# A change to a kernel

A Trainium2 kernel in raw Bass. Each change is traced through the code before it is run; then its result is given, and at the end why.

## The inputs

From the reference program:

~~~python
D_MODEL = 1024
BATCH = 1
SEQ = 256
DEPTH = 1
FOX_HEADS = 8
FOX_HEAD_DIM = 64
FOX_WIDTH = FOX_HEADS * FOX_HEAD_DIM
RET_HEADS = 4
RET_HEAD_DIM = 128
RET_WIDTH = RET_HEADS * RET_HEAD_DIM
MIX_WIDTH = FOX_WIDTH + RET_WIDTH
D_FF = 4 * D_MODEL
Q_BLOCK = 128
RET_CHUNK = 128
ROPE_BASE = 10000.0
EPS = 1e-6
N_MOD = 6
IN_COLS = 4 * FOX_WIDTH + FOX_HEADS + 4 * RET_WIDTH
DEPTH_2 = 2
NSA_HEADS = 8
NSA_KV_GROUPS = 2
NSA_HPG = NSA_HEADS // NSA_KV_GROUPS
NSA_HEAD_DIM = 64
NSA_WIDTH = NSA_HEADS * NSA_HEAD_DIM
NSA_KV_WIDTH = NSA_KV_GROUPS * NSA_HEAD_DIM
NSA_N_KV = 6
CMP_BLOCK = 32
CMP_STRIDE = 16
SEL_BLOCK = 64
SEL_TOP_N = 16
WINDOW = 512
NSA_QBLOCK = 64
POOL_WINDOWS = (2, 4, 8, 16)
POOL_GROUPS = len(POOL_WINDOWS)
POOL_WIDTH = D_MODEL - NSA_WIDTH
POOL_GROUP_DIM = POOL_WIDTH // POOL_GROUPS
A_IN = NSA_WIDTH + NSA_N_KV * NSA_KV_WIDTH + 3 * NSA_HEADS + POOL_WIDTH
GLA_HEADS = 4
GLA_KEY_WIDTH = D_MODEL // 2
GLA_VAL_WIDTH = D_MODEL
GLA_GATE_RANK = 16
def setup_inputs(seed=0):
    out = dict(first_inputs(seed))
    for name, value in second_inputs(seed + 1).items():
        if name != "x":
            out[name + "_2"] = value
    return out
def setup_inputs(seed=0):
    import zlib
    import numpy as np
    out = dict(_drawn_inputs(seed))
    spreads = {}
    factors = {'q_norm_gain': 8.0,
     'k_norm_gain': 8.0,
     'fox_out_gain': 8.0,
     'ret_out_gain': 7.239,
     'a_cmp_pos_2': 7.672,
     'a_cmp_b1_2': 54.69,
     'c_gate_b_2': 5.543}
    for name, (base, spread) in spreads.items():
        noise = np.random.default_rng([zlib.crc32(name.encode()), seed]).standard_normal(out[name].shape)
        drawn = base * np.exp(spread * noise) if base else spread * noise
        out[name] = __import__('jax').numpy.asarray(drawn.astype(out[name].dtype))
    for name, factor in factors.items():
        out[name] = (out[name] * factor).astype(out[name].dtype)
    return out
~~~

## The kernel

This version passes the check below. Parts that the changes do not touch are left out, as marked.

~~~python
from contextlib import ExitStack
import concourse.bass as bass
from concourse import mybir
F32 = mybir.dt.float32
F32R = mybir.dt.float32r
BF16 = mybir.dt.bfloat16
ACT = mybir.ActivationFunctionType
ALU = mybir.AluOpType
AX = mybir.AxisListType.X
P = 128
D = 1024
S = 256
NT = S // P
KC = D // P
# ... lines 15 to 20 left out
RAW = 6
SPL = 6
LEAD = 3
BLK = 4
KPT = 2
# ... lines 26 to 30 left out
W_IN = [0, 512, 1024, 1536, 2056, 2568, 3080, 3592]
# ... lines 32 to 35 left out
T_IN = 0
T_OUT = T_IN + BLK * len(W_IN)
T_MLP0 = T_OUT + 2 * BLK
T_AIN = T_MLP0 + MLP_TILES
T_AOUT = T_AIN + BLK * len(A_IN)
T_MLP1 = T_AOUT + 2 * BLK
T_CIN = T_MLP1 + MLP_TILES
# ... lines 43 to 57 stand in the diff
    return seq
RAW_SEQ = raw_plan()
W_AT = [r for r, (kind, n) in enumerate(RAW_SEQ) if kind == "w"]
ADA_AT = [r for r, (kind, n) in enumerate(RAW_SEQ) if kind == "ada"]
def raw_of(s):
# ... lines 63 to 70 stand in the diff
C_SBUF = C_MIX + 512
C_TRC, C_SUF, C_IND, C_CAU = C_MIX, C_MIX + 128, C_MIX + 256, C_MIX + 258
C_GLA = 386
# ... lines 74 to 76 left out
def constants():
# ... lines 78 to 83 left out
    c[:, C_TRI:C_TRI + P] = s <= t
    c[:, C_TRI + P:C_TRI + 2 * P] = 1.0
# ... lines 86 to 118 left out
def block_program(nc, dram, out):
    with ExitStack() as ctx:
        def sb(name, shape, dt=F32):
            return ctx.enter_context(nc.sbuf_tensor(name, shape, dt))
        def sem(name):
            return ctx.enter_context(nc.semaphore(name))
# ... lines 125 to 128 left out
        hT_hi = sb("hT_hi", [P, KC, S], F32R)
        hT_lo = sb("hT_lo", [P, KC, S], F32R)
        acc = sb("acc", [P, 6 * D])
        rows = sb("rows", [P, 2, D])
        proj = sb("proj", [P, NT, 3072])
        qT = sb("qT", [P, 2 * D])
# ... lines 135 to 140 left out
        cst = sb("cst", [P, C_SBUF])
# ... lines 142 to 147 left out
        cvec = sb("cvec", [P, 4, KC])
# ... lines 149 to 155 left out
        rstd = sb("rstd", [P, 80])
# ... lines 157 to 166 left out
        PJ = ctx.enter_context(nc.psum_tensor("PJ", [P, 4, 512], F32))
        AT = ctx.enter_context(nc.psum_tensor("AT", [P, 4, 512], F32))
# ... lines 169 to 171 left out
        raw_done = sem("raw_done")
        w_used = sem("w_used")
# ... lines 174 to 177 left out
        acc_zero, ld_bada, ld_bada2 = sem("acc_zero"), sem("ld_bada"), sem("ld_bada2")
        exp_c = sem("exp_c")
        cast_done = sem("cast_done")
        mod_mm, mod_row = sem("mod_mm"), sem("mod_row")
# ... lines 182 to 184 left out
        src_ready = sem("src_ready")
        tr_done, hThi_done, hTlo_done = sem("tr_done"), sem("hThi_done"), sem("hTlo_done")
# ... lines 187 to 212 left out
        def bank(pb, t):
            return PJ[:, 2 * (pb % 2) + t, :]
        B_IN, B_OUT = 0, 8
# ... lines 216 to 227 left out
        S_N1, S_FQ, S_FK, S_FO, S_RO, S_N2, S_LN, S_GO = 0, 2, 18, 34, 50, 58, 62, 70
# ... lines 229 to 232 left out
        NSA_O = (3, 0)
        PV_DONE = [(2, 6), (14, 18)]
        def rows_of(t):
# ... lines 236 to 242 stand in the diff
                return AT[:, 2 * j + t, :]
            return AT[:, 2 * t + j, :]
        u4 = lambda a: a[:, :, :].rearrange("p a (b s) -> p (a b) s", b=2)
        def split_dst(n, j):
            if n in (1, 7) and j == 0:
                return u4(uhi), u4(ulo)
            return hT_hi[:, 4 * j:4 * j + 4, :], hT_lo[:, 4 * j:4 * j + 4, :]
# ... lines 250 to 253 left out
        raw_slot = lambda r: raw[:, r % RAW, :]
        block = ctx.enter_context(nc.Block())
        @block.sync
        def _(sp):
            def fetch(r, src, view=None):
                if r >= RAW:
                    sp.wait_ge(raw_done, r - RAW + 1)
                dst = raw_slot(r)
                sp.dma_start(dst if view is None else view(dst), src).then_inc(raw_full[r % RAW], 16)
            def fetch_w(s, src, view=None):
                fetch(raw_of(s), src, view)
                r = raw_of(s) + 1
                while r < len(RAW_SEQ) and RAW_SEQ[r][0] == "ada":
                    fetch_ada(r)
# ... lines 268 to 276 stand in the diff
            def fetch_block(w, s0, col, n=512):
                for i in range(BLK):
                    fetch_w(s0 + i, *proj_tile(w, i * KPT * P, col, n))
            def fetch_out(w, s0, row0):
                q = 0
                for half in range(2):
                    for h in range(2):
                        for i in range(2):
                            fetch_w(s0 + q, *proj_tile(w, (row0 + 512 * half) % D + i * KPT * P, 512 * h))
                            q += 1
            w1_view = lambda d: d.rearrange("p (k n) -> p k n", k=4)
            def fetch_mlp(w1, w2, s0):
                at = lambda v, n: bass.ds(v, n) if not isinstance(v, int) else slice(v, v + n)
                def up(j, half):
                    src = w1[half * 512:(half + 1) * 512, at(j * FFB, FFB)]
# ... lines 292 to 296 left out
                for k, f in enumerate([up(0, 0), up(0, 1), up(1, 0), up(1, 1), down(0, 0), down(0, 1), up(2, 0), up(2, 1)]):
                    fetch_w(s0 + k, *f)
                with sp.Fori(0, TURNS) as i:
                    for q in range(TURN):
                        for k, (src, view) in enumerate(steps(i * TURN + q)):
                            r = raw_of(s0 + 8 + 4 * q + k)
                            sp.wait_ge(raw_done, i * (4 * TURN) + (r - RAW + 1))
                            dst = raw_slot(r)
                            sp.dma_start(dst if view is None else view(dst), src).then_inc(raw_full[r % RAW], 16)
# ... lines 306 to 314 stand in the diff
            for b, (col, n) in enumerate(A_IN):
                fetch_block(dram["a_w_in_2"][0], T_AIN + BLK * b, col, n)
            fetch_out(dram["a_w_out_2"][0], T_AOUT, 512)
            fetch_mlp(dram["mlp_w1_2"][0], dram["mlp_w2_2"][0], T_MLP1)
            for b, col in enumerate(C_IN):
                fetch_block(dram["c_w_in_2"][0], T_CIN + BLK * b, col)
            fetch_out(dram["c_w_out_2"][0], T_COUT, 0)
            fetch_mlp(dram["mlp_w1_2"][1], dram["mlp_w2_2"][1], T_MLP2)
            for t in range(NT):
                for j in range(2):
                    sp.wait_ge(src_ready, units(9) + 2 * t + j + 1)
# ... lines 326 to 329 left out
        def _(pool):
# ... lines 331 to 338 left out
            nc.gpsimd.memset(acc[:, 0:2 * D], 0.0).then_inc(acc_zero, 1)
            pool.wait_ge(acc_zero, 1)
            pool.dma_start(acc[0:1, 0:2 * D], dram["b_ada"][:, 0:2 * D]).then_inc(ld_bada, 16)
            nc.gpsimd.memset(acc[:, 2 * D:], 0.0).then_inc(acc_zero, 1)
            pool.wait_ge(acc_zero, 2)
            pool.dma_start(acc[0:1, 2 * D:], dram["b_ada"][:, 2 * D:]).then_inc(ld_bada2, 16)
# ... lines 345 to 350 left out
            pool.wait_ge(tr_done, units(1))
            pool.wait_ge(acc_zero, 4)
            nc.gpsimd.memset(qT[64:P, :], 0.0).then_inc(acc_zero, 1)
            pool.wait_ge(acc_zero, 5)
            pool.dma_start(qT[64:72, :], dram["sel_c"]).then_inc(ld_sel, 16)
# ... lines 356 to 363 left out
            pool.wait_ge(src_ready, units(2))
            pool.dma_start(tab[:, :], dram["bands_c"]).then_inc(ld_tab, 16)
            def load_ln(n):
                g, b = (("ln1_g_2", "ln1_b_2"), ("ln2_g_2", "ln2_b_2"))[n % 2]
                bcast(rows[:, 0, :], dram[g][n // 2]).then_inc(ld_row, 16)
                bcast(rows[:, 1, :], dram[b][n // 2]).then_inc(ld_row, 16)
# ... lines 370 to 372 left out
            pool.wait_ge(src_ready, units(4))
# ... lines 374 to 381 left out
            bcast(acc[:, GB:GB + 512], dram["c_gate_b_2"][0]).then_inc(ld_gla, 16)
            bcast(acc[:, NG:NG + 256], dram["c_norm_g_2"][0]).then_inc(ld_gla, 16)
            pool.dma_start(acc[0:16, GW2:GW2 + 512], dram["c_gate_w2_2"][0]).then_inc(ld_gla, 16)
            pool.dma_start(cst[:, C_MIX:C_MIX + C_GLA], dram["const_c"][:, C_SBUF:]).then_inc(ld_gla, 16)
# ... lines 386 to 389 left out
            pool.wait_ge(src_ready, units(6))
# ... lines 391 to 393 left out
            pool.wait_ge(src_ready, units(7))
# ... lines 395 to 399 left out
            pool.wait_ge(src_ready, units(9))
# ... lines 401 to 404 left out
        def _(act):
            order = [0]
            def link(ins):
                order[0] += 1
                ins.then_inc(aseq, 1)
                act.wait_ge(aseq, order[0])
            nxt = [0]
            def hi_to(s1):
                while nxt[0] <= s1:
                    s = nxt[0]
                    r = raw_of(s)
                    act.wait_ge(raw_full[r % RAW], 16 * (r // RAW + 1))
                    if s >= SPL:
                        act.wait_ge(w_used, s - SPL + 1)
                    nc.scalar.activation(whi[:, s % SPL, :], raw_slot(r), ACT.Copy).then_inc(hi_done, 1)
                    nxt[0] += 1
# ... lines 421 to 425 left out
            def quarter_hi(n, q):
                t, j = QUARTERS[n][q]
                act.wait_ge(tr_done, units(n) + q + 1)
                if n in T_LAST and in_hT(n, j):
                    act.wait_ge(w_used, T_LAST[n])
                nc.scalar.activation(split_dst(n, j)[0][:, :, rows_of(t)],
                                     tr_bank(n, t, j).rearrange("p (c s) -> p c s", c=4),
                                     ACT.Copy).then_inc(hThi_done, 1)
            def mod_row_out(n):
                for j in range(2):
                    act.wait_ge(mod_mm, 2 * n + 2)
# ... lines 437 to 451 left out
            def mlp(m, s0):
                j0 = m * MLP_STEPS
                def hi(k, i):
                    s, r = s0 + k, raw_of(s0 + k)
                    act.wait_ge(raw_full[r % RAW], i * (4 * TURN // RAW * 16) + 16 * (r // RAW + 1))
                    act.wait_ge(w_used, i * (4 * TURN) + (s - SPL + 1))
                    nc.scalar.activation(whi[:, s % SPL, :], raw_slot(r), ACT.Copy).then_inc(hi_done, 1)
                def relu(j, i=None):
# ... lines 460 to 462 left out
                    act.wait_ge(w_used, at(used, 4 * TURN))
# ... lines 464 to 470 left out
                for t in range(NT):
# ... lines 472 to 475 left out
                    else:
                        act.wait_ge(w_used, s0 + 2)
# ... lines 478 to 491 left out
                hi_to(s0 + MLP_TILES - 1)
                relu(MLP_STEPS - 1)
            act.dma_start(cvec[:, 0, :], dram["c"].rearrange("a (k p) -> p (a k)", p=P),
# ... lines 495 to 497 left out
            act.dma_start(cst[:, 0:C_MIX], dram["const_c"][:, 0:C_MIX]).then_inc(ld_cst, 16)
            act.wait_ge(ld_c, 16)
            nc.scalar.activation(cvec[:, 1, :], cvec[:, 0, :], ACT.Exp, scale=-1.0).then_inc(exp_c, 1)
            act.wait_ge(ld_x, 16 * NT)
            for t in range(NT):
                nc.scalar.activation(kT[:, t * D:(t + 1) * D], x[:, t, :], ACT.Square,
                                     accum_out=stat[:, S_N1 + t:S_N1 + t + 1]).then_inc(sq_done, 1)
# ... lines 505 to 511 stand in the diff
            act.dma_start(qkgain[:, 0:1], dram["q_norm_gain"].rearrange("a d -> d a"),
# ... lines 513 to 522 stand in the diff
            act.dma_start(cst[:, C_MIX:], dram["const_c"][:, C_MIX:C_SBUF]).then_inc(ld_cst, 16)
            act.dma_start(fgain, dram["fox_out_gain"].rearrange("a h d -> a (h d)").broadcast_to(
                [P, 512])).then_inc(ld_sm, 16)
# ... lines 526 to 535 left out
                          allow_slow_non_contiguous=True).then_inc(ld_sm, 16)
            def ff_logs():
                act.wait_ge(ff_abs, 1)
# ... lines 539 to 545 stand in the diff
                    nc.scalar.activation(sc[:, t, :], bank(b, t), ACT.Square).then_inc(sq_done, 1)
            def minus_cum():
                act.wait_ge(cum_mm, 1)
# ... lines 549 to 552 left out
            def heads_out(f):
                t, j = (f // 2) % 2, f % 2
                act.wait_ge(hd_tr, f + 1)
                if f == 0:
                    act.wait_ge(cast_done, 3)
                dst = (qT if f < 4 else kT)[0:64, :].rearrange("d (h s) -> d h s", h=8)
                gain = qkgain[:, 2:3] if f < 4 else qkgain[:, 1:2]
                nc.scalar.activation(dst[:, 4 * j:4 * j + 4, rows_of(t)],
                                     AT[0:64, 2 + f % 2, :].rearrange("d (h s) -> d h s", h=4), ACT.Copy,
                                     scale=gain).then_inc(hd_done, 1)
            def block_out(pb, s_end, col, n=512, scale=1.0):
                act.wait_ge(w_used, s_end)
# ... lines 565 to 582 left out
            def turned_out(f):
                t = f % 2
                act.wait_ge(src_ready, units(1) + 2)
                act.wait_ge(rt_tr, f + 1)
                nc.scalar.activation(rows[:, f // 2, :].rearrange("d (h s) -> d h s", h=4)[:, :, rows_of(t)],
# ... lines 588 to 591 left out
                act.wait_ge(sc_free, 6 + t)
                nc.scalar.activation(sc[:, 0, :], AT[:, 2 + t, :], ACT.Square).then_inc(sq_done, 1)
            def gates_ln(b, col):
# ... lines 595 to 603 stand in the diff
                15: [lambda: exps(4), lambda: gates_ln(3, OG)], 16: [lambda: exps(5)],
                17: [lambda: gate_sig(0, proj[:, 0, OG:OG + 512]), lambda: gate_sig(1, proj[:, 1, OG:OG + 512])],
                18: [lambda: fox_squares(1)],
                21: [lambda: turned_out(0), lambda: turned_out(1)],
                22: [lambda: quarter_hi(1, 0), lambda: quarter_hi(1, 1), lambda: mod_row_out(2)],
                25: [lambda: turned_out(2), lambda: turned_out(3)],
                27: [lambda: block_out(6, T_IN + 28, RV)],
# ... lines 611 to 614 left out
            tiles(T_OUT, T_OUT + 4, {
                0: [lambda: gate_sig(2, proj[:, 0, RG:RG + 512]), lambda: gate_sig(3, proj[:, 1, RG:RG + 512])],
                1: [lambda: mod_row_out(4)], 2: [lambda: quarter_hi(1, 2), lambda: quarter_hi(1, 3)],
# ... lines 618 to 667 left out
            def u_out():
                act.wait_ge(w_used, T_AIN + 16)
                for t in range(NT):
                    nc.scalar.activation(proj[:, t, N_U:N_U + 512], bank(B_AIN + 3, t), ACT.Copy).then_inc(bank_free[1], 1)
# ... lines 672 to 681 left out
            def nsa_hi(t):
                act.wait_ge(at_pv, PV_DONE[1][t])
                act.wait_ge(cv_mm, 1)
                act.wait_ge(w_used, T_AOUT)
# ... lines 686 to 750 left out
            def r_ln(j):
                act.wait_ge(w_used, T_CIN + 20 + 4 * j)
# ... lines 753 to 767 left out
            tiles(T_COUT, T_COUT + 4, {
                0: [lambda: r_sig(1)], 2: [lambda: quarter_hi(7, 2), lambda: quarter_hi(7, 3)],
            })
            hi_to(T_MLP2 + 1)
            for q in range(4):
                quarter_hi(8, q)
                hi_to(T_MLP2 + 3) if q == 1 else None
            mlp(2, T_MLP2)
        @block.vector
        def _(dve):
            order = [0]
            def link(ins):
                order[0] += 1
# ... lines 781 to 792 stand in the diff
                    if kind == "w":
                        dve.wait_ge(hi_done, n + 1)
                        tt(wlo[:, n % SPL, :], raw_slot(r), whi[:, n % SPL, :].bitcast(F32),
                           ALU.subtract).then_inc(raw_done, 1)
                    else:
# ... lines 798 to 805 stand in the diff
                    lo_to(s + LEAD)
                    for step in after.get(s - s0, ()):
                        step()
            def quarter_lo(n, q):
                t, j = QUARTERS[n][q]
                dve.wait_ge(hThi_done, units(n) + q + 1)
                hi, lo = split_dst(n, j)
                tt(lo[:, :, rows_of(t)], tr_bank(n, t, j).rearrange("p (c s) -> p c s", c=4),
                   hi[:, :, rows_of(t)].bitcast(F32), ALU.subtract).then_inc(hTlo_done, 1)
            asked = [0]
            def rstd_wait():
                asked[0] += 1
                dve.wait_ge(rstd_ready, asked[0])
            def variance(col, n, width, eps=EPS):
                ts(stat[:, col:col + n], stat[:, col:col + n], 1.0 / width, eps, ALU.mult, ALU.add).then_inc(var_ready, 1)
            mod = lambda i: acc[:, i * D:(i + 1) * D]
            half = lambda j: slice(512 * j, 512 * (j + 1))
            def product_wait(pb, t, h, s_end):
                if t == 0:
                    dve.wait_ge(prod_done, 2 * PROD[pb] + h + 1)
                else:
                    dve.wait_ge(w_used, s_end[h])
# ... lines 828 to 835 left out
            def ln_half(n, pb, t, h, s_end):
                product_wait(pb, t, h, s_end)
                xs = x[:, t, half(h)]
                stt(xs, xs, ALPHA, bank(pb + h, t), ALU.mult, ALU.add).then_inc(bank_free[(pb + h) % 2], 1)
                dve.wait_ge(bank_free[(pb + h) % 2], 2 * ((pb + h) // 2) + t + 1)
                link(nc.vector.bn_stats(bn[:, t, 6 * h:6 * h + 6], xs))
            def ln_end(n, t, between=None):
                c = S_LN + 2 * n + t
                link(nc.vector.bn_aggr(bn[:, t, 12:14], bn[:, t, 0:12].rearrange("p (a b) -> p a b", a=2)))
                ts(stat[:, c:c + 1], bn[:, t, 13:14], LN_EPS, None, ALU.add).then_inc(var_ready, 1)
                dve.wait_ge(ld_row, 32 * (n + 1))
                for j in range(2):
                    xs = x[:, t, half(j)]
                    link(stt(xs, xs, bn[:, t, 12:13], rows[:, 0, half(j)], ALU.subtract, ALU.mult))
                    rstd_wait() if j == 0 else None
                    stt(xs, xs, rstd[:, c:c + 1], rows[:, 1, half(j)], ALU.mult, ALU.add).then_inc(src_ready, 1)
# ... lines 852 to 862 left out
            def gate_min(k, z, e):
                dve.wait_ge(gt_ln, k + 1)
                return stt(e, z, 0.0, e, ALU.min, ALU.subtract).then_inc(gt_min, 1)
            def mlp(m, s0):
                j0 = m * MLP_STEPS
                def lo(k, i):
                    s, r = s0 + k, raw_of(s0 + k)
                    dve.wait_ge(hi_done, i * (4 * TURN) + (s + 1))
                    tt(wlo[:, s % SPL, :], raw_slot(r), whi[:, s % SPL, :].bitcast(F32), ALU.subtract)\
                        .then_inc(raw_done, 1)
# ... lines 873 to 888 left out
                lo_to(s0 + 7)
# ... lines 890 to 895 left out
                nxt[0] = raw_of(s0 + MLP_TILES - 8)
                lo_to(s0 + MLP_TILES - 5)
                square(MLP_STEPS - 2)
                lo_to(s0 + MLP_TILES - 1)
                square(MLP_STEPS - 1)
            dve.wait_ge(exp_c, 1)
            link(ts(cvec[:, 1, :], cvec[:, 1, :], 1.0, None, ALU.add))
# ... lines 903 to 932 stand in the diff
            def ff_start():
                dve.wait_ge(ff_mm, 1)
                lf2 = lambda k: lf[:, k, :].rearrange("p (t h) -> p t h", t=NT)
                link(tt(lf2(0), AT[:, 0, 0:16].rearrange("p (t h) -> p t h", t=NT),
                        bfor[:, :].unsqueeze(1).broadcast_to([P, NT, 8]), ALU.add))
                stt(lf[:, 1, :], lf[:, 0, :], -1.0, lf[:, 0, :], ALU.mult, ALU.max).then_inc(ff_abs, 1)
            def ff_end():
                dve.wait_ge(ff_ln, 1)
                stt(lf[:, 4, :], lf[:, 0, :], 0.0, lf[:, 3, :], ALU.min, ALU.subtract).then_inc(ff_done, 1)
            def head_norm(b, col, sq0):
                for t in range(NT):
                    c = col + 8 * t
                    dve.wait_ge(sq_done, sq0 + t + 1)
                    ins = nc.vector.tensor_reduce(stat[:, c:c + 8], heads8(sc[:, t, :]), AX, ALU.add)
                    ins.then_inc(sc_free, 1)
                    dve.wait_ge(sc_free, 2 * b + t + 1)
                    variance(c, 8, 64)
                for t in range(NT):
                    c = col + 8 * t
                    rstd_wait()
                    tt(heads8(proj[:, t, FQ + 512 * b:FQ + 512 * (b + 1)]), heads8(bank(b, t)),
                       wide(rstd[:, c:c + 8], 64), ALU.mult).then_inc(qk_norm, 1)
                    dve.wait_ge(qk_norm, 2 * b + t + 1)
                    dve.nop().then_inc(bank_free[b % 2], 1)
            def cum_rows():
# ... lines 958 to 986 left out
            def fox_final(t):
                rstd_wait()
# ... lines 989 to 993 left out
                tt(o, o, proj[:, t, OG:OG + 512], ALU.mult).then_inc(src_ready, 1)
# ... lines 995 to 999 left out
            def rotate(b, dst, k):
                dve.wait_ge(w_used, T_IN + BLK * (b + 1))
# ... lines 1002 to 1021 left out
            def ret_norm():
# ... lines 1023 to 1025 left out
                for t in range(NT):
                    rstd_wait()
                    link(tt(proj[:, t, FK:FK + 512].rearrange("p (h d) -> p h d", h=4),
                            AT[:, 2 + t, :].rearrange("p (h d) -> p h d", h=4),
                            wide(rstd[:, S_RO + 4 * t:S_RO + 4 * t + 4], P), ALU.mult))
                    link(tt(proj[:, t, FK:FK + 512], proj[:, t, FK:FK + 512], rgain, ALU.mult))
            def ret_gates():
                for t in range(NT):
                    o = proj[:, t, FK:FK + 512]
                    gate_min(2 + t, bank(7, t), proj[:, t, RG:RG + 512])
                    tt(o, o, bank(7, t), ALU.mult).then_inc(bank_free[1], 1)
            def ret_final():
                for t in range(NT):
                    o = proj[:, t, FK:FK + 512]
                    dve.wait_ge(bank_free[1], 2 * 3 + t + 1)
# ... lines 1041 to 1048 stand in the diff
                     lambda: squares_summed(7, S_FO, 8, 64, 5)],
                15: [lambda: probs_out(3), lambda: maxima(4), out_gates],
                16: [lambda: probs_out(4), lambda: maxima(5), lambda: fox_final(0)],
# ... lines 1052 to 1061 left out
            lo_to(T_MLP0 + 1)
# ... lines 1063 to 1069 left out
            def norm2_end(t, between=None):
# ... lines 1071 to 1075 left out
                rstd_wait()
                dve.wait_ge(mod_row, 6)
                for j in range(2):
                    h = qT[:, t * D + 512 * j:t * D + 512 * (j + 1)]
                    stt(h, h, rstd[:, c:c + 1], mod(3)[:, half(j)], ALU.mult, ALU.add).then_inc(src_ready, 1)
# ... lines 1081 to 1092 left out
            for t in range(NT):
                for h in range(2):
                    add_gated(B_MLP0, t, h, (T_AIN, T_AIN), mod(5)).then_inc(src_ready, 1)
# ... lines 1096 to 1123 left out
            def compressed_out():
                dve.wait_ge(c2_mm, 1)
                nc.vector.tensor_copy(gel[:, 0, 0:30], AT[0:64, 0, 64:94]).then_inc(c2_done, 1)
                tt(proj[0:HC, 0, VCB:VCB + 512].rearrange("r (h d) -> r h d", h=8),
                   AT[0:HC, 0, 96:160].unsqueeze(1).broadcast_to([HC, 8, 64]),
                   cst[0:HC, C_HM:C_HM + 8].unsqueeze(2).broadcast_to([HC, 8, 64]), ALU.mult).then_inc(c2_done, 1)
# ... lines 1130 to 1165 left out
            def nsa_lo(t):
                dve.wait_ge(on_hi, t + 1)
                tt(hT_lo[:, 0:4, rows_of(t)], AT[:, NSA_O[t], :].rearrange("p (c s) -> p c s", c=4),
                   hT_hi[:, 0:4, rows_of(t)].bitcast(F32), ALU.subtract).then_inc(on_lo, 1)
# ... lines 1170 to 1212 left out
            def gla_abs():
                for t in range(NT):
                    dve.wait_ge(z_mm, t + 1)
                    link(tt(la(t), AT[:, 2 + t, :], acc[:, GB:GB + 512], ALU.add))
                    stt(prT[:, t, :], la(t), -1.0, la(t), ALU.mult, ALU.max).then_inc(z_abs, 1)
            def gla_log():
                for t in range(NT):
                    dve.wait_ge(z_ln, t + 1)
                    stt(la(t), la(t), 0.0, prT[:, t, :], ALU.min, ALU.subtract).then_inc(loga_done, 1)
# ... lines 1222 to 1229 left out
            def gla_causal():
                for t in range(NT):
                    dve.wait_ge(ga_mm, t + 1)
                    tt(prT[:, t, :].rearrange("p (h s) -> p h s", h=4),
                       AT[:, 2 + t, :].rearrange("p (h s) -> p h s", h=4),
                       cst[:, C_CAU:C_CAU + P].unsqueeze(1).broadcast_to([P, 4, P]), ALU.mult).then_inc(ga_done, 1)
# ... lines 1236 to 1249 left out
            def gla_norm(t):
# ... lines 1251 to 1257 left out
                rstd_wait()
# ... lines 1259 to 1266 left out
            def r_logit(j):
                for t in range(NT):
                    o = proj[:, t, half(j)]
                    tt(o, o, bank(B_CIN + 4 + j, t), ALU.mult).then_inc(bank_free[j], 1)
            def r_final(j):
                for t in range(NT):
# ... lines 1273 to 1275 left out
                    tt(o, o, r_at(j, t), ALU.mult).then_inc(src_ready, 1)
# ... lines 1277 to 1294 left out
        def _(pe):
            mm = nc.tensor.matmul
            def transposes(n, q, src, waits=()):
                t, j = QUARTERS[n][q]
                pe.wait_ge(src_ready, units(n) + q + 1)
                for s, v in waits:
                    pe.wait_ge(s, v)
                for c in range(4):
                    ins = nc.tensor.transpose(tr_bank(n, t, j)[:, c * P:(c + 1) * P], src(t, 4 * j + c), ident)
                ins.then_inc(tr_done, 1)
            from_x = lambda t, c: x[:, t, c * P:(c + 1) * P]
            from_q = lambda t, c: qT[:, t * D + c * P:t * D + (c + 1) * P]
# ... lines 1307 to 1311 left out
            def tile_part(o, s, t, hi, lo, k0, n=512, start=False, stop=False):
                for kk in range(KPT):
                    w = slice(512 * kk, 512 * kk + n)
                    ins = three(o[:, 0:n], hi[:, k0 + kk, rows_of(t)], lo[:, k0 + kk, rows_of(t)], whi[:, s % SPL, w],
                                wlo[:, s % SPL, w], start and kk == 0, stop and kk == KPT - 1)
                return ins
# ... lines 1318 to 1320 left out
            def tile_of(pb, s0, i, n=512):
                s = s0 + i
                pe.wait_ge(raw_done, raw_of(s) + 1)
                for t in range(NT):
                    if i == 0:
                        bank_wait(pb, t)
                    ins = tile_part(bank(pb, t), s, t, hT_hi, hT_lo, KPT * i, n, i == 0, i == BLK - 1)
                ins.then_inc(w_used, 1)
            def first_block(pb, s0, stage, turn1):
                for t in range(NT):
# ... lines 1331 to 1333 left out
                    for i in range(BLK):
                        if i % 2 == 0:
                            pe.wait_ge(hTlo_done, units(stage) + 2 * t + i // 2 + 1)
                        if t == 0:
                            pe.wait_ge(raw_done, raw_of(s0 + i) + 1)
                        ins = tile_part(bank(pb, t), s0 + i, t, hT_hi, hT_lo, KPT * i, 512, i == 0, i == BLK - 1)
                        if t == NT - 1:
                            ins.then_inc(w_used, 1)
            def out_first(pb, s0, q):
                h, i = q // 2, q % 2
                pe.wait_ge(raw_done, raw_of(s0 + q) + 1)
# ... lines 1345 to 1348 left out
                ins.then_inc(w_used, 1)
            def out_second(pb, s0, k0, done, ready, early):
                for t in range(NT):
                    pe.wait_ge(done, ready + t + 1)
                    for q in range(4):
# ... lines 1354 to 1357 left out
                        if t == 0:
                            pe.wait_ge(raw_done, raw_of(s) + 1)
                        ins = tile_part(bank(pb + h, t), s, t, hT_hi, hT_lo, k0 + KPT * i, stop=i == 1)
                        if t == NT - 1:
                            ins.then_inc(w_used, 1)
# ... lines 1363 to 1370 left out
            def mod_bcast(n, bank0):
                pe.wait_ge(raw_done, ADA_AT[KC * n + KC - 1] + 1)
                i = ADA_ORDER[n]
                for j in range(2):
                    ins = mm(AT[:, bank0 + j, :], cst[:, C_TRI + P:C_TRI + 2 * P],
                             acc[:, i * D + 512 * j:i * D + 512 * (j + 1)], start=True, stop=True)
                    ins.then_inc(mod_mm, 1)
            def mlp(m, s0, pb, stage, src, early=None, spare=None):
                j0 = m * MLP_STEPS
                def up_first(t, half):
                    pe.wait_ge(hTlo_done, units(stage) + 2 * t + half + 1)
                    s = s0 + half
                    if t == 0:
                        pe.wait_ge(raw_done, raw_of(s) + 1)
# ... lines 1385 to 1389 left out
                    if t == NT - 1:
                        ins.then_inc(w_used, 1)
# ... lines 1392 to 1401 left out
                def up(j, k0, i=None, middle=None):
# ... lines 1403 to 1405 left out
                    for half in range(2):
                        s = s0 + k0 + half
                        pe.wait_ge(raw_done, at(raw_of(s) + 1, 4 * TURN))
# ... lines 1409 to 1421 left out
                        ins.then_inc(w_used, 1)
# ... lines 1423 to 1427 left out
                def down(j, k0, i=None, first=False):
                    at = lambda v, d: v if i is None else i * d + v
                    pe.wait_ge(ulo_done, at(j0 + j + 1, TURN))
                    for f in range(2):
                        s = s0 + k0 + f
                        pe.wait_ge(raw_done, at(raw_of(s) + 1, 4 * TURN))
# ... lines 1434 to 1438 left out
                        ins.then_inc(w_used, 1)
# ... lines 1440 to 1457 left out
                for t in range(NT):
                    for j, k0 in ((14, 60), (15, 62)):
                        for f in range(2):
                            s = s0 + k0 + f
                            last = j == MLP_STEPS - 1 and f == 1
                            if t == 0:
                                if f == 0:
                                    pe.wait_ge(ulo_done, j0 + j + 1)
                                pe.wait_ge(raw_done, raw_of(s) + 1)
# ... lines 1467 to 1472 left out
                            if t == NT - 1:
                                ins.then_inc(w_used, 1)
            def softmax_scores(n):
# ... lines 1476 to 1481 left out
                for u, h in enumerate(heads):
                    rows = slice(0, 104) if fox else slice(0, 64)
# ... lines 1484 to 1498 left out
            def mixer(pb, s0, stage, turn1, cols, between):
                first_block(pb, s0, stage, turn1)
                for b, n in enumerate(cols):
                    for i in range(BLK):
                        if b:
                            tile_of(pb + b, s0 + BLK * b, i, n)
                        if b or i == BLK - 1:
                            for step in between.get(BLK * b + i, ()):
                                step()
            def quarters(n, src, qs, waits=()):
                def run():
# ... lines 1510 to 1520 stand in the diff
            def cumulate():
                pe.wait_ge(ff_done, 1)
                for p0, c0 in ((64, 0), (96, S)):
                    mm(AT[p0:p0 + 8, 1, c0:c0 + S], lf[:, 4, 0:8], cst[:, C_TRI:C_TRI + S], start=True, stop=False)
                    ins = mm(AT[p0:p0 + 8, 1, c0 + P:c0 + S], lf[:, 4, 8:16], cst[:, C_TRI:C_TRI + P],
                             start=False, stop=True)
                ins.then_inc(cum_mm, 1)
            def head_transposes(f):
                t, j = (f // 2) % 2, f % 2
                pe.wait_ge(qk_norm, 2 * (f // 4) + t + 1)
                if f >= 2:
                    pe.wait_ge(hd_done, f - 1)
                c0 = FQ if f < 4 else FK
                for a in range(4):
                    h = 4 * j + a
                    ins = nc.tensor.transpose(AT[0:64, 2 + f % 2, a * P:(a + 1) * P],
                                              proj[:, t, c0 + 64 * h:c0 + 64 * (h + 1)], ident)
                ins.then_inc(hd_tr, 1)
# ... lines 1539 to 1576 left out
            def ret_scores(h):
# ... lines 1578 to 1582 left out
                mm(AT[:, h % 2, S:S + P], k[:, P:S], q[:, P:S], start=True, stop=True).then_inc(rs_mm, 1)
            def ret_values(h):
                pe.wait_ge(rp_done, h + 1)
                if h == 0:
                    pe.wait_ge(bank_free[0], 8)
                    pe.wait_ge(hTlo_done, units(1) + 2)
                v = lambda t: proj[:, t, RV + h * P:RV + (h + 1) * P]
                o = slice(h * P, (h + 1) * P)
                mm(AT[:, 2, o], pr[:, h % 2, 0:P], v(0), start=True, stop=True)
                mm(AT[:, 3, o], pr[:, h % 2, P:S], v(0), start=True, stop=False)
                mm(AT[:, 3, o], pr[:, h % 2, S:S + P], v(1), start=False, stop=True).then_inc(rv_mm, 1)
            def scale_row():
                pe.wait_ge(rp_done, 4)
                mod_bcast(3, 0)
            def shift_row():
                pe.wait_ge(mod_row, 4)
# ... lines 1599 to 1606 stand in the diff
                15: [lambda: V_(2), lambda: T_(3), lambda: S_(4)], 16: [lambda: V_(3), lambda: T_(4), lambda: S_(5)],
                17: [lambda: V_(4), lambda: T_(5)], 18: [lambda: V_(5)],
                21: [lambda: turn(0), lambda: turn(1)], 22: [fox_quarters, gate_row],
                25: [lambda: turn(2), lambda: turn(3)],
                26: [lambda: ret_scores(0), lambda: ret_scores(1)],
                27: [lambda: ret_values(0), lambda: ret_scores(2), lambda: ret_values(1), lambda: ret_scores(3)],
# ... lines 1613 to 1619 stand in the diff
                out_first(B_OUT, T_OUT, q)
                if q == 1:
                    shift_row()
# ... lines 1623 to 1625 left out
            out_second(B_OUT, T_OUT, 4, hTlo_done, units(1) + 2, quarters(2, from_q, (0,), [(mod_row, 6)]))
            def gate_f_row():
                mod_bcast(5, 2)
            mlp(0, T_MLP0, B_MLP0, 2, from_q, quarters(3, from_x, (0, 1)), gate_f_row)
# ... lines 1630 to 1733 left out
            S_, T_, V_ = nsa_scores, nsa_probs, nsa_values
            between = {
# ... lines 1736 to 1747 left out
            between = {0: [lambda: V_(11), lambda: T_(12), lambda: S_(14)],
# ... lines 1749 to 1778 left out
            def cumulated():
                for t in range(NT):
# ... lines 1781 to 1783 left out
                    mm(AT[:, 2 * t + 1, :], cst[:, C_SUF:C_SUF + P], la, start=True, stop=True).then_inc(b_mm, 1)
# ... lines 1785 to 1837 left out
            between = {
# ... lines 1839 to 1846 left out
            for q in range(4):
                if q == 0:
                    pe.wait_ge(hTlo_done, units(7) + 2)
# ... lines 1850 to 1865 left out
    arrays, dram = {}, {}
# ... lines 1867 to 1869 left out
        dram[name] = nc.dram_tensor(f"in_{name}_dram", a.shape, _mybir.dt.from_np(a.dtype), kind="ExternalInput").ap()
# ... lines 1871 to 1874 left out
~~~

## The check

Each version is built for the chip and then run in the instruction-level simulator with its race detector on. The run must end, and the outputs must be finite and agree with the reference within bounds. A version can fail by a data race, a semaphore race, a deadlock, NaN or inf, wrong values, a read of memory that it has not written, or a refusal by the build. The simulator fills memory that was never written with NaN and refuses most reads of bytes that still belong to an earlier tile.

## Change 1, to the kernel above

~~~diff
--- before.py
+++ after.py
@@ -43,15 +43,16 @@
 T_COUT = T_CIN + BLK * len(C_IN)
 T_MLP2 = T_COUT + 2 * BLK
 T_END = T_MLP2 + MLP_TILES
+FIRST = [(0, 0), (0, 1), (1, 0), (1, 1), (0, 2), (0, 3), (1, 2), (1, 3)]
 ADA_ORDER = [1, 0, 2, 4, 3, 5]
 ADA_FIRST = 2 * KC
 def raw_plan():
-    seq = [("ada", n) for n in range(ADA_FIRST)]
+    seq = [("ada", n) for n in range(KC)] + [("w", s) for s in range(4)] + [("ada", n) for n in range(KC, ADA_FIRST)]
     n = ADA_FIRST
-    for s in range(T_END):
+    for s in range(4, T_END):
         seq.append(("w", s))
         k = s - T_MLP0
-        if (4 <= s < 36 and s % 4 != 3) or k in (2, 3, 4, 5, 56, 57, 58, 59):
+        if (8 <= s < 36 and s % 7 != 0) or k in (2, 3, 4, 5, 56, 57, 58, 59):
             seq.append(("ada", n))
             n += 1
     assert n == 6 * KC
@@ -63,8 +64,8 @@
     return W_AT[s]
 def units(n):
     return 4 * n - (4 if n > 4 else 0)
-QUARTERS = {n: [(0, 0), (0, 1), (1, 0), (1, 1)] for n in (0, 2, 3, 5, 6, 8)}
-QUARTERS[1] = QUARTERS[7] = [(0, 0), (1, 0), (0, 1), (1, 1)]
+QUARTERS = {n: [(0, 0), (0, 1), (1, 0), (1, 1)] for n in (2, 3, 5, 6, 8)}
+QUARTERS[0] = QUARTERS[1] = QUARTERS[7] = [(0, 0), (1, 0), (0, 1), (1, 1)]
 C_ID, C_TRI, C_NEG, C_M01, C_MNG, C_HM = 0, 128, 384, 512, 542, 572
 C_MIX = 580
 C_COS, C_SIN = C_MIX, C_MIX + 256
@@ -236,7 +237,7 @@
             return slice(t * P, (t + 1) * P)
         def tr_bank(n, t, j):
             if n == 0:
-                return (PJ[:, 2, :], PJ[:, 3, :], AT[:, 0, :], AT[:, 1, :])[2 * t + j]
+                return AT[:, 1 + 2 * t, :]
             if n == 1:
                 return AT[:, 2 + t, :]
             if n == 7:
@@ -268,9 +269,13 @@
                     r += 1
             def fetch_ada(r):
                 n = RAW_SEQ[r][1]
-                col = ADA_ORDER[n // KC] * D
-                k = n % KC
-                fetch(r, dram["w_ada"][0, k * P:(k + 1) * P, col:col + D])
+                rows = slice(n % KC * P, (n % KC + 1) * P)
+                if n < ADA_FIRST:
+                    fetch(r, dram["w_ada"][0, rows, 0:2 * D].rearrange("p (a b c) -> p a b c", a=2, b=2)[:, :, n // KC, :],
+                          lambda d: d.rearrange("p (a c) -> p a c", a=2))
+                else:
+                    col = ADA_ORDER[n // KC] * D
+                    fetch(r, dram["w_ada"][0, rows, col:col + D])
             def proj_tile(w, row, col, n=512):
                 src = w[row:row + KPT * P, col:col + n].rearrange("(k p) n -> p k n", p=P)
                 return src, lambda d: d.rearrange("p (k n) -> p k n", k=KPT)[:, :, 0:n]
@@ -306,9 +311,11 @@
                 for k, f in enumerate([down(13, 0), down(13, 1), up(15, 0), up(15, 1),
                                        down(14, 0), down(14, 1), down(15, 0), down(15, 1)]):
                     fetch_w(s0 + MLP_TILES - 8 + k, *f)
-            for r in range(ADA_FIRST):
+            for r in range(KC):
                 fetch_ada(r)
-            for b, col in enumerate(W_IN):
+            for q, (b, i) in enumerate(FIRST):
+                fetch_w(T_IN + q, *proj_tile(dram["w_in"][0], i * KPT * P, W_IN[b]))
+            for b, col in list(enumerate(W_IN))[2:]:
                 fetch_block(dram["w_in"][0], T_IN + BLK * b, col)
             fetch_out(dram["w_out"][0], T_OUT, 0)
             fetch_mlp(dram["w_mlp_in"][0], dram["w_mlp_out"][0], T_MLP0)
@@ -505,7 +512,11 @@
             act.wait_ge(ld_cst, 16)
             nc.scalar.activation(identb[:, :], ident, ACT.Copy).then_inc(cast_done, 1)
             nc.scalar.activation(negb[:, :], cst[:, C_NEG:C_NEG + P], ACT.Copy).then_inc(cast_done, 1)
-            act.wait_ge(raw_done, ADA_FIRST - 4)
+            hi_to(0)
+            quarter_hi(0, 0)
+            hi_to(2)
+            quarter_hi(0, 1)
+            hi_to(3)
             act.dma_start(wsm[:, :, 0:8], dram["w_in"][0][:, FF_COL:FF_COL + 8].rearrange(
                 "(k p) n -> p k n", p=P)).then_inc(ld_sm, 16)
             act.dma_start(bfor[:, :], dram["b_forget"].broadcast_to([P, 8])).then_inc(ld_sm, 16)
@@ -513,10 +524,10 @@
                           allow_slow_non_contiguous=True).then_inc(ld_sm, 16)
             act.dma_start(qkgain[:, 1:2], dram["k_norm_gain"].rearrange("a d -> d a"),
                           allow_slow_non_contiguous=True).then_inc(ld_sm, 16)
-            hi_to(1)
-            for q in range(4):
-                quarter_hi(0, q)
-                hi_to(3) if q == 1 else None
+            hi_to(4)
+            quarter_hi(0, 2)
+            hi_to(5)
+            quarter_hi(0, 3)
             act.wait_ge(ld_sm, 64)
             nc.scalar.activation(qkgain[:, 2:3], qkgain[:, 0:1], ACT.Copy, scale=0.125).then_inc(cast_done, 1)
             nc.scalar.activation(wsm_hi[:, :, 0:8], wsm[:, :, 0:8], ACT.Copy).then_inc(wsm_hi_done, 1)
@@ -539,7 +550,7 @@
                 link(nc.scalar.activation(lf[:, 2, :], lf[:, 1, :], ACT.Exp, scale=-1.0))
                 nc.scalar.activation(lf[:, 3, :], lf[:, 2, :], ACT.Ln, bias=1.0).then_inc(ff_ln, 1)
             def head_squares(b):
-                act.wait_ge(w_used, T_IN + BLK * (b + 1))
+                act.wait_ge(w_used, T_IN + (6, 8)[b])
                 for t in range(NT):
                     if b > 0:
                         act.wait_ge(sc_free, 2 * (b - 1) + t + 1)
@@ -595,9 +606,8 @@
                 act.wait_ge(w_used, T_IN + BLK * (b + 1))
                 gate_ln([bank(b, t) for t in range(NT)], [proj[:, t, col:col + 512] for t in range(NT)])
             tiles(T_IN, T_OUT, {
-                3: [ff_logs, lambda: head_squares(0)], 5: [minus_cum],
-                6: [lambda f=f: heads_out(f) for f in range(4)],
-                7: [lambda: head_squares(1)],
+                5: [ff_logs, lambda: head_squares(0)], 7: [lambda: head_squares(1), minus_cum],
+                8: [lambda f=f: heads_out(f) for f in range(4)],
                 10: [lambda f=f: heads_out(f) for f in range(4, 8)],
                 11: [lambda: block_out(2, T_IN + 12, FV), lambda: exps(0)],
                 12: [lambda: exps(1)], 13: [lambda: exps(2)], 14: [lambda: exps(3), lambda: fox_squares(0)],
@@ -781,12 +791,12 @@
                 ins.then_inc(dseq, 1)
                 dve.wait_ge(dseq, order[0])
             tt, ts, stt = nc.vector.tensor_tensor, nc.vector.tensor_scalar, nc.vector.scalar_tensor_tensor
-            ada_at = lambda n: acc[:, ADA_ORDER[n // KC] * D:(ADA_ORDER[n // KC] + 1) * D]
             heads8 = lambda a: a.rearrange("p (h d) -> p h d", h=8)
             wide = lambda a, d: a.unsqueeze(2).broadcast_to([P, a.shape[1], d])
             nxt = [0]
             def lo_to(s1):
-                end = W_AT[s1 + 1] if s1 + 1 < T_END else len(RAW_SEQ)
+                raw_to(W_AT[s1 + 1] if s1 + 1 < T_END else len(RAW_SEQ))
+            def raw_to(end):
                 while nxt[0] < end:
                     r = nxt[0]
                     kind, n = RAW_SEQ[r]
@@ -798,8 +808,12 @@
                         dve.wait_ge(raw_full[r % RAW], 16 * (r // RAW + 1))
                         if r >= 1:
                             dve.wait_ge(raw_done, r)
-                        stt(ada_at(n), raw_slot(r), cvec[:, 3, n % KC:n % KC + 1], ada_at(n), ALU.mult, ALU.add)\
-                            .then_inc(raw_done, 1)
+                        if n < ADA_FIRST:
+                            sums = acc[:, 0:2 * D].rearrange("p (a b c) -> p a b c", a=2, b=2)[:, :, n // KC, :]
+                            tile = raw_slot(r).rearrange("p (a c) -> p a c", a=2)
+                        else:
+                            sums, tile = acc[:, ADA_ORDER[n // KC] * D:(ADA_ORDER[n // KC] + 1) * D], raw_slot(r)
+                        stt(sums, tile, cvec[:, 3, n % KC:n % KC + 1], sums, ALU.mult, ALU.add).then_inc(raw_done, 1)
                     nxt[0] += 1
             def tiles(s0, s1, after):
                 for s in range(s0, s1):
@@ -903,30 +917,37 @@
             link(nc.vector.reciprocal(cvec[:, 2, :], cvec[:, 1, :]))
             link(tt(cvec[:, 3, :], cvec[:, 2, :], cvec[:, 0, :], ALU.mult))
             dve.wait_ge(ld_bada, 16)
-            lo_to(-1)
-            dve.wait_ge(ld_bada2, 16)
+            raw_to(KC)
             for t in range(NT):
                 dve.wait_ge(sq_done, t + 1)
                 variance(S_N1 + t, 1, D)
-            dve.wait_ge(mod_mm, 2)
-            for t in range(NT):
-                for j in range(2):
-                    ins = stt(qT[:, t * D + 512 * j:t * D + 512 * (j + 1)], AT[:, j, :], 1.0, x[:, t, half(j)],
-                              ALU.add, ALU.mult)
-            link(ins)
-            dve.wait_ge(mod_mm, 4)
-            def shifted(t):
-                rstd_wait()
-                for j in range(2):
-                    h = qT[:, t * D + 512 * j:t * D + 512 * (j + 1)]
-                    stt(h, h, rstd[:, S_N1 + t:S_N1 + t + 1], AT[:, 2 + j, :], ALU.mult, ALU.add).then_inc(src_ready, 1)
-            shifted(0)
-            shifted(1)
+            def scaled(t, j):
+                dve.wait_ge(mod_mm, 2 * j + 1)
+                return stt(qT[:, t * D + 512 * j:t * D + 512 * (j + 1)], AT[:, 0, :], 1.0, x[:, t, half(j)],
+                           ALU.add, ALU.mult)
+            def shifted(t, j):
+                dve.wait_ge(mod_mm, 2 * j + 2)
+                rstd_wait() if j == 0 else None
+                h = qT[:, t * D + 512 * j:t * D + 512 * (j + 1)]
+                stt(h, h, rstd[:, S_N1 + t:S_N1 + t + 1], AT[:, 2, :], ALU.mult, ALU.add).then_inc(src_ready, 1)
+            link(scaled(0, 0))
+            shifted(0, 0)
             lo_to(0)
             quarter_lo(0, 0)
+            lo_to(1)
+            link(scaled(1, 0))
+            shifted(1, 0)
+            lo_to(2)
             quarter_lo(0, 1)
             lo_to(3)
+            link(scaled(0, 1))
+            shifted(0, 1)
+            dve.wait_ge(ld_bada2, 16)
+            lo_to(4)
             quarter_lo(0, 2)
+            link(scaled(1, 1))
+            shifted(1, 1)
+            lo_to(5)
             quarter_lo(0, 3)
             dve.wait_ge(wsm_hi_done, 1)
             tt(wsm_lo[:, :, 0:8], wsm[:, :, 0:8], wsm_hi[:, :, 0:8].bitcast(F32), ALU.subtract).then_inc(wsm_done, 1)
@@ -1041,8 +1062,8 @@
                     dve.wait_ge(gt_sig, 2 + t + 1)
                     tt(o, o, proj[:, t, RG:RG + 512], ALU.mult).then_inc(src_ready, 1)
             tiles(T_IN, T_OUT, {
-                3: [ff_start, ff_end, lambda: head_norm(0, S_FQ, 2)], 5: [cum_rows],
-                7: [lambda: head_norm(1, S_FK, 4)],
+                5: [ff_start, ff_end, lambda: head_norm(0, S_FQ, 2)],
+                7: [lambda: head_norm(1, S_FK, 4), cum_rows],
                 11: [lambda: maxima(0)], 12: [lambda: probs_out(0), lambda: maxima(1)],
                 13: [lambda: probs_out(1), lambda: maxima(2)],
                 14: [lambda: fox_out(0), lambda: probs_out(2), lambda: maxima(3),
@@ -1510,11 +1531,42 @@
                     for q in qs:
                         transposes(n, q, src, waits)
                 return run
+            def mod_half(j):
+                pe.wait_ge(raw_done, ADA_AT[KC * j + KC - 1] + 1)
+                for i in range(2):
+                    c = ADA_ORDER[i] * D + 512 * j
+                    mm(AT[:, 2 * i, :], cst[:, C_TRI + P:C_TRI + 2 * P], acc[:, c:c + 512], start=True, stop=True)\
+                        .then_inc(mod_mm, 1)
+            def first_half(t):
+                pe.wait_ge(hTlo_done, units(0) + t + 1)
+                for q in range(4):
+                    b, i = FIRST[q]
+                    if t == 0 and q == 2:
+                        transposes(0, 1, from_q)
+                    if t == 0:
+                        pe.wait_ge(raw_done, raw_of(T_IN + q) + 1)
+                    ins = tile_part(bank(B_IN + b, t), T_IN + q, t, hT_hi, hT_lo, KPT * i, start=i == 0)
+                    if t == NT - 1:
+                        ins.then_inc(w_used, 1)
+            def second_half(b, t):
+                pe.wait_ge(hTlo_done, units(0) + NT + t + 1)
+                for q in (4 + 2 * b, 5 + 2 * b):
+                    i = FIRST[q][1]
+                    if t == 0:
+                        pe.wait_ge(raw_done, raw_of(T_IN + q) + 1)
+                    ins = tile_part(bank(B_IN + b, t), T_IN + q, t, hT_hi, hT_lo, KPT * i, stop=i == BLK - 1)
+                    if t == NT - 1:
+                        ins.then_inc(w_used, 1)
             pe.wait_ge(ld_cst, 16)
-            mod_bcast(0, 0)
-            mod_bcast(1, 2)
+            mod_half(0)
             transposes(0, 0, from_q)
-            transposes(0, 1, from_q)
+            first_half(0)
+            first_half(1)
+            mod_half(1)
+            transposes(0, 2, from_q)
+            second_half(0, 0)
+            transposes(0, 3, from_q)
+            second_half(0, 1)
             def forget_logits():
                 pe.wait_ge(wsm_done, 1)
                 small(8, AT, ff_mm)
@@ -1599,8 +1651,7 @@
                 mod_bcast(4, 0)
             S_, T_, V_ = fox_scores, prob_transposes, fox_values
             between = {
-                3: [forget_logits], 5: [cumulate],
-                6: [lambda f=f: head_transposes(f) for f in range(4)],
+                8: [lambda f=f: head_transposes(f) for f in range(4)],
                 10: [lambda f=f: head_transposes(f) for f in range(4, 8)],
                 11: [lambda: S_(0)], 12: [lambda: T_(0), lambda: S_(1)],
                 13: [lambda: V_(0), lambda: T_(1), lambda: S_(2)], 14: [lambda: V_(1), lambda: T_(2), lambda: S_(3)],
@@ -1613,7 +1664,15 @@
                 28: [lambda: ret_values(2), lambda: ret_values(3)],
                 30: [scale_row],
             }
-            mixer(B_IN, T_IN, 0, quarters(0, from_q, (2, 3), [(src_ready, 4)]), [512] * len(W_IN), between)
+            forget_logits()
+            for t in range(NT):
+                second_half(1, t)
+            cumulate()
+            for b in range(2, len(W_IN)):
+                for i in range(BLK):
+                    tile_of(B_IN + b, T_IN + BLK * b, i)
+                    for step in between.get(BLK * b + i, ()):
+                        step()
             for q in range(4):
                 if q == 0:
                     pe.wait_ge(hTlo_done, units(1) + 2)
~~~

### Trace

1. Hunks in order.
- `raw_plan`, `FIRST`: ada 0..7, w0..3, ada 8..15, then w4 onward; the later ada condition changes.
- `QUARTERS[0]` becomes (0,0),(1,0),(0,1),(1,1). `tr_bank(0)` becomes AT bank 1+2t.
- `fetch_ada`: the first 16 tiles hold half j of both shift and scale. SP fetches tiles 0..7 in `FIRST` order.
- ACT: the `raw_done` wait goes; `hi_to` and `quarter_hi` interleave; `head_squares` waits 6 or 8; `tiles` keys move.
- DVE: `raw_to`, 3-D ada sums, `scaled`/`shifted` per quarter, a later `ld_bada2`, `tiles` keys.
- PE: `mod_half`, `first_half`, `second_half`, then an explicit loop replaces `mixer`.

2. Does the plan still hold 48 ada tiles? For 8 <= s < 36 there are 28 values; 14, 21, 28 and 35 drop out, leaving 24. Adding 8 MLP positions gives 32, and 16+32 = 48, so the assertion holds. At s = 36 exactly 40 ada tiles precede, as before, and the later positions are unchanged, so `raw_of` from there on and the `Fori` ring phases are unchanged.

3. Are the later ada groups ready? Group 2 (16..23) ends after w16 and is used at step 22. Group 3 ends after w25 and is used at step 30. Group 4 takes s=26,27,29..34; `shift_row` at tile 33 needs the one after w34. DVE reaches `lo_to(34)` at step 31, and w34 needs `w_used` 29. No PE wait at 33 feeds that.

4. Ada data. Source `[P,2,2,512][:, :, j, :]` is [P,2,512]; the slot view `p (a c)` is [P,2,512]; `sums` is the same view of `acc[:,0:2D]`. `mod_half(0)` reads columns 1024 and 0, `mod_half(1)` 1536 and 512. With `ADA_ORDER[0]=1`, scale goes to AT bank 0 and shift to bank 2, which is what `scaled` and `shifted` read. The row bias is present: `ld_bada` 16 is waited before `raw_to(KC)`. Ada 16 first appears in `lo_to(8)`, after the `ld_bada2` wait.

5. Ring. w0 is r=8, slot 2, `raw_full[2]` >= 32; its fetch waits `raw_done` 3. r=14 reuses slot 2 after `raw_done` 9, which is w0's subtract, itself after `hi_done` 1. Hence ACT's wait cannot meet r=14's increment. SP's order is r=0..7, w0..3, r=12..19 through the `fetch_w` tail, then w4: this matches `RAW_SEQ`. Tiles 4,5 are block 0 rows i=2,3; 6,7 are block 1 rows i=2,3.

6. Can the opening deadlock?
- PE `mod_half(0)` waits `raw_done` 8; DVE gives it in `raw_to(8)`. `mod_mm` 1,2 release `scaled(0,0)`/`shifted(0,0)`, giving `src_ready` 1 and then `tr_done` 1.
- ACT has done `hi_to(0)`, then `quarter_hi(0,0)`, then w1,w2. DVE does w0, `quarter_lo(0,0)`, w1, `shifted(1,0)` with `src_ready` 2, w2.
- PE `first_half(0)` uses tiles 0,1 (`raw_done` 9,10), then transpose 1, then tile 2 (11). ACT `quarter_hi(0,1)`, w3; DVE `quarter_lo(0,1)`, w3 (12) and ada to 20.
- PE `mod_half(1)` waits 20 and gives `mod_mm` 3,4. DVE `src_ready` 3, w4 (ACT `hi_to(4)` precedes `quarter_hi(0,2)`), `quarter_lo(0,2)`, `src_ready` 4, w5.
- PE `second_half(0,0)` needs `hTlo_done` 3 and `raw_done` 22. ACT does w5 after `quarter_hi(0,2)`, before needing `tr_done` 4. No cycle.

7. Do the AT banks get overwritten early? Transpose 2 rewrites bank 1 after PE waited `hTlo_done` 1; transpose 3 rewrites bank 3 after `hTlo_done` 2. Each `quarter_lo` waits its `hThi_done`, so both readers are finished. `mod_half(1)` rewrites banks 0 and 2: `src_ready` 2, waited by transpose 1, follows `link(scaled(1,0))` and signals `shifted(1,0)` complete. Other concurrent accesses lie in different banks, so the collision rule in the Trainium skill's PSUM page is not touched. Each DVE instruction has one PSUM tensor at most.

8. Does splitting the accumulation lose partial sums? The same PSUM page says a first matmul clears bits for its whole bank. Block 0 uses PJ banks 0,1 and block 1 uses 2,3, one group per bank. Only i=0 starts, and only i=3 stops. Nothing else writes those banks between, since `tr_bank(0)` has left PJ.

9. hT coverage: tiles i=0,1 read chunks 0..3, gated by `hTlo_done` t+1 for (t,0); i=2,3 read chunks 4..7, gated by 3+t for (t,1). These match the new quarter order in every engine. `w_used` rises only on t=1, after t=0 was issued earlier on PE; the Trainium skill's TensorE page states matmuls complete in program order.

10. `wsm` and forget path. The ACT DMAs still total 64 on `ld_sm`. `forget_logits` waits `wsm_done`, after `hTlo_done` 4, so hT is complete and AT bank 0's reader `scaled(1,1)` is linked. `small`'s body is left out, but its inputs are complete here.

11. Block 1 and `tiles`. ACT and DVE at s=3,4 produce w6,w7 (`w_used` 1,2), independent of `forget_logits`. At s=5, w8 needs `w_used` 3; then `ff_start`, `ff_end`, `head_squares(0)` with `w_used` 6, meaning q=5,t=1 finished block 0. PE finishes tiles 6,7, giving 8, and `cumulate` gets `ff_done`. At s=7 `head_squares(1)` and `head_norm(1)` run before `minus_cum` and `cum_rows`; `cum_mm` needs only `ff_done`. `cumulate` writes AT bank 1, free since `quarter_lo(0,2)`.

12. Step 8: PE needs w8 from s=5 and `bank_free[0]` from `head_norm(0)`. Heads 0..3 use AT banks 2,3 with `qk_norm` 1,2, and f=2 waits `hd_done` 1; ACT reaches `heads_out` after w11 (`w_used` 6) and `cum_mm`. At s=10 ACT needs w13 (`w_used` 8), then heads 4..7, for which PE needs only w9,w10. It advances. The order of `sq_done`, `sc_free` and `rstd_wait` uses is unchanged. Pool's rstd lines and the bodies of `cum_rows` and `minus_cum` are left out; the printed order of norm requests is retained.

13. qT: `heads_out` writes rows 0..63 after `hd_tr`, which follows all stage-0 transposes on PE. `scaled(t,j)` touches only its own 512 columns, and each is linked before `shifted` reads it, closing the same-engine stale read.

14. Forecast: no fault found. The riskiest access is `mod_half(1)` rewriting AT banks 0 and 2, closed by `pe.wait_ge(src_ready, units(n) + q + 1)` in transpose 1. Residual risk lies in the omitted lines. The version is expected to pass.

Verdict before the run: it passes the check (chance of passing: 86 in 100).

### Result

The version passed the check.

## Why change 1 passed

A near version deadlocked:

~~~text
DeadlockException: Deadlock detected!
simulate(): machine quiescent with 46 timeline(s) still parked — deadlock:
  core 0 I-1197: parked on SemWait { wait: SyncWait { sync_type: semaphore, id: 131, ant_name: Some("tr_done"), wait_mode: sem_ge_imm, wait_value: Some(4), wait_reg: None }, receive_overhead_ns: 8 }
  core 0 I-1288: parked on SemWait { wait: SyncWait { sync_type: semaphore, id: 131, ant_name: Some("tr_done"), wait_mode: sem_ge_imm, wait_value: Some(2), wait_reg: None }, receive_overhead_ns: 8 }
[cut]
~~~

From that version to this one:

~~~diff
--- before.py
+++ after.py
@@ -515,5 +515,5 @@
             hi_to(0)
             quarter_hi(0, 0)
-            hi_to(1)
+            hi_to(2)
             quarter_hi(0, 1)
             hi_to(3)
@@ -935,7 +935,8 @@
             lo_to(0)
             quarter_lo(0, 0)
+            lo_to(1)
             link(scaled(1, 0))
             shifted(1, 0)
-            lo_to(1)
+            lo_to(2)
             quarter_lo(0, 1)
             lo_to(3)
@@ -1541,4 +1542,6 @@
                 for q in range(4):
                     b, i = FIRST[q]
+                    if t == 0 and q == 2:
+                        transposes(0, 1, from_q)
                     if t == 0:
                         pe.wait_ge(raw_done, raw_of(T_IN + q) + 1)
@@ -1559,5 +1562,4 @@
             transposes(0, 0, from_q)
             first_half(0)
-            transposes(0, 1, from_q)
             first_half(1)
             mod_half(1)
~~~

The opening is a chain of waits across three queues. PE's `first_half(0)` needs `raw_done` 9 and 10 for tiles 0 and 1, then 11 and 12 for tiles 2 and 3. DVE reaches tile 3 only in `lo_to(3)`, after `quarter_lo(0, 1)`. That step needs `hThi_done` 2, which ACT's `quarter_hi(0, 1)` gives only after `tr_done` 2.

The line that keeps this acyclic is `transposes(0, 1, from_q)` under `if t == 0 and q == 2:`. PE passes `raw_done` 10, and `src_ready` 2 depends on no later PE work. The transpose is therefore issued before PE asks for 11.

The near version put the transpose after the whole of `first_half(0)`. PE then held at tile 2 for `raw_done` 11, which DVE there gave only in `lo_to(3)`, while DVE and ACT waited for that transpose. The added `lo_to(2)` with ACT's `hi_to(2)` alone would only move the hold to tile 3 and `raw_done` 12. I-1288, parked on `tr_done` 2, is likely ACT's `quarter_hi(0, 1)`. I-1197, on `tr_done` 4, is likely Pool's `pe`-dependent `pool.wait_ge(tr_done, units(1))`, a consequence.

The rule comes from the code: each engine's program puts these waits in sequence, and their dependencies must not form a cycle. The message confirms the stall.

The trace in hindsight. The forecast was right. Step 6 decided it: it runs "(`raw_done` 9,10), then transpose 1, then tile 2 (11)" and follows ACT and DVE to `hTlo_done` 2. That is the order the near version lacked. The recount agrees: w0 to w3 give `raw_done` 9 to 12, `mod_half(1)` needs 20, w4 and w5 give 21 and 22. 

Step 14 singled out `mod_half(1)`; its quoted wait does close that bank reuse, but the near run broke at the transpose order closed in step 6. Steps 10 and 12 rested partly on left-out bodies (`small`, `cum_rows`, `minus_cum`, Pool's rstd lines). The pass settles those doubts for the simulator only; a chip run is not run.

To carry over. When a change interleaves transposes with weight tiles on PE, list the `raw_done` values PE requires before each transpose, and check that DVE can supply them without passing a step that needs that same transpose.
